# A change to a kernel

A Trainium2 kernel in raw Bass. Each change is traced through the code before it is run; then its result is given, and at the end why.

## The inputs

From the reference program:

~~~python
D_MODEL = 1024
BATCH = 1
SEQ = 256
DEPTH = 2
EPS = 1e-6
BLOCK_Q = 128
D_FF = 2816
GLA_HEADS = 4
GLA_DK = 64
GLA_DV = 128
GLA_GATE_RANK = 16
GLA_GATE_NORMALIZER = 16.0
GLA_CHUNK = 64
FOX_HEADS = 8
FOX_DH = 64
DSA_HEADS = 16
DSA_DH = 64
DSA_LATENT = 256
IDX_HEADS = 8
IDX_DIM = 64
TOPK_MAX = 256
T5_BUCKETS = 32
T5_MAX_DIST = 128
N_EVEN = (DEPTH + 1) // 2
N_ODD = DEPTH // 2
EVEN_SIZES = (GLA_HEADS * GLA_DK, GLA_HEADS * GLA_DK, GLA_HEADS * GLA_DV, GLA_HEADS * GLA_DV, GLA_GATE_RANK,
              FOX_HEADS * FOX_DH, FOX_HEADS * FOX_DH, FOX_HEADS * FOX_DH, FOX_HEADS)
ODD_SIZES = (DSA_HEADS * DSA_DH, DSA_LATENT, IDX_HEADS * IDX_DIM, IDX_DIM, IDX_HEADS)
D_IN_EVEN = sum(EVEN_SIZES)
D_IN_ODD = sum(ODD_SIZES)
EVEN_SPLITS = tuple(int(v) for v in np.cumsum(EVEN_SIZES)[:-1])
ODD_SPLITS = tuple(int(v) for v in np.cumsum(ODD_SIZES)[:-1])
D_MIX_EVEN = GLA_HEADS * GLA_DV + FOX_HEADS * FOX_DH
D_MIX_ODD = DSA_HEADS * DSA_DH
N_HEADS = 8
def setup_inputs(seed=0):
    out = dict(first_inputs(seed))
    for name, value in second_inputs(seed + 1).items():
        if name != "x":
            out[name + "_2"] = value
    return out
def setup_inputs(seed=0):
    import zlib
    import numpy as np
    out = dict(_drawn_inputs(seed))
    spreads = {}
    factors = {'gla_b_gate': 5.069,
     'gla_norm_g': 3.243,
     'mla_kv_norm_g': 8.0,
     'final_norm_g': 2.691,
     'conv_dw_b_2': 7.91,
     'conv_ln_g_2': 26.032,
     'conv_ln_b_2': 24.769}
    for name, (base, spread) in spreads.items():
        noise = np.random.default_rng([zlib.crc32(name.encode()), seed]).standard_normal(out[name].shape)
        drawn = base * np.exp(spread * noise) if base else spread * noise
        out[name] = __import__('jax').numpy.asarray(drawn.astype(out[name].dtype))
    for name, factor in factors.items():
        out[name] = (out[name] * factor).astype(out[name].dtype)
    return out
~~~

## The kernel

This version passes the check below. Parts that the changes do not touch are left out, as marked.

~~~python
import math
from contextlib import ExitStack
import numpy as np
import concourse.bass as bass
from concourse import mybir
ALU = mybir.AluOpType
ACT = mybir.ActivationFunctionType
F32 = mybir.dt.float32
F32R = mybir.dt.float32r
I32 = mybir.dt.int32
P = 128
T = 256
TB = T // P
D = 1024
KT = D // P
# ... lines 16 to 24 left out
HD = 64
SCALE = HD ** -0.5
DV = 128
# ... lines 28 to 32 left out
ROT = HD // 4
ALPHA = 4 ** 0.25
RING = 4
AHEAD = 3
# ... lines 37 to 54 left out
def constants():
# ... lines 56 to 59 left out
    half = ROT // 2
# ... lines 61 to 70 left out
def laid_out(inputs):
# ... lines 72 to 78 left out
    for n, row, at in VECTORS:
# ... lines 80 to 86 left out
    small = np.zeros((P, KT, 40), np.float32)
# ... lines 88 to 98 left out
def weight_chunks(a):
# ... lines 100 to 112 left out
    ffn = [feed_forward("ffn", a["ffn_w_in"][i // 2, i % 2], a["ffn_w_out"][i // 2, i % 2]) for i in range(4)]
# ... lines 114 to 126 left out
class Signal:
    def __init__(self, sem):
        self.sem, self.first, self.times, self.total = sem, {}, {}, 0
    def plan(self, stage, times):
        self.first[stage], self.times[stage] = self.total, times
        self.total += times
    def at(self, stage, n=None):
        return self.first[stage] + (self.times[stage] if n is None else n)
def build(nc, A, out, upto=None):
    ctx = ExitStack()
    def sb(name, shape, dt=F32):
        return ctx.enter_context(nc.sbuf_tensor(name, shape, dt))
    def signal(name):
        return Signal(ctx.enter_context(nc.semaphore(name)))
    STAGES = [("rms", "rms0"), ("ffn", "ffn0"), ("rms", "rms1"), ("even", "even"), ("rms", "rms2"), ("ffn", "ffn1"),
# ... lines 142 to 146 left out
    if upto is not None:
        STAGES = STAGES[:[s for _, s in STAGES].index(upto) + 1]
    KIND = {s: k for k, s in STAGES}
    CHUNKS_OF = {"ffn": 2 * FF_STEPS + 4 * len(DOWN["ffn"]), "sq": FF2_STEPS + 4 * len(DOWN["sq"]), "even": 16, "odd": 11, "mix": 26}
    base, n_chunks = {}, 0
    for kind, s in STAGES:
        base[s] = n_chunks
# ... lines 154 to 159 left out
    xn = sb("xn", [P, KT, T])
    xx = sb("xx", [P, KT, 2, T], F32R)
    xh, xl = xx[:, :, 0, :], xx[:, :, 1, :]
# ... lines 163 to 165 left out
    rstd = sb("rstd", [P, T])
    ident = sb("ident", [P, P])
# ... lines 168 to 173 left out
    nm = sb("nm", [P, 4, 2])
    rs = sb("rs", [P, 4, 2])
    ri = sb("ri", [P, 4, 2])
    cmask = sb("cmask", [P, 384])
# ... lines 178 to 183 stand in the diff
    dots = sb("dots", [P, 2, 2])
    even_const = sb("even_const", [P, 8 * P + 3 * T])
    arena_at = -(-nc.sbuf_base // 32) * 32
    arena = sb("arena", [P, ARENA])
    hx = nc.alloc_sbuf_tensor_at("hx", [P, FF2_TILES, 2, T], F32R, offset=arena_at)
    class Carver:
        def __init__(self, at=0):
# ... lines 191 to 207 left out
    pj = c.take(12 * 512, "p (n t) -> p n t", n=12)
    glow = c.take(T)
    at_z = c.at
    zs, za, gk = c.take(2 * T), c.take(2 * T), c.take(2 * T)
    fz, fa, fsum = c.take(T), c.take(T), c.take(T)
    gs = c.take(2 * T, "p (m t) -> p m t", m=2)
# ... lines 214 to 219 left out
    keT = c.take(2 * T, "p (b m d) -> p b m d", b=2, m=2)
    state = c.take(3 * 2 * DV, "p (c m v) -> p c m v", c=3, m=2)
# ... lines 222 to 231 left out
    osq, ocol, orstd = Carver(at_z).take(4 * T), Carver(at_e).take(16, "p (r i) -> p r i", r=2), Carver(at_k).take(4 * T)
# ... lines 233 to 235 left out
    kix, wix = c.take(T), c.take(T)
# ... lines 237 to 274 left out
    psum = ctx.enter_context(nc.psum_tensor("bank", [P, 8, 512], F32))
    bank = [psum[:, i, :] for i in range(8)]
    STAT = 6
# ... lines 278 to 283 left out
    chunk_used = signal("chunk_used")
# ... lines 285 to 294 left out
    stat_made = signal("stat_made")
    gate_scaled = signal("gate_scaled")
    silu_scaled = signal("silu_scaled")
    root_made = signal("root_made")
# ... lines 299 to 310 left out
    spread = signal("spread")
    rstd_made = signal("rstd_made")
    xn_made = signal("xn_made")
# ... lines 314 to 324 left out
    proj_out = signal("proj_out")
    wsm_loaded = signal("wsm_loaded")
    small_made = signal("small_made")
    gla_pe = signal("gla_pe")
    gla_act = signal("gla_act")
    gla_dve = signal("gla_dve")
    fox_split = signal("fox_split")
    wuk_loaded = signal("wuk_loaded")
    bias_loaded = signal("bias_loaded")
    bias_scaled = signal("bias_scaled")
# ... lines 335 to 341 stand in the diff
    score_made = signal("score_made")
    ns_made = signal("ns_made")
# ... lines 344 to 365 left out
    cln_dve = signal("cln_dve")
    merged = signal("merged")
# ... lines 368 to 375 stand in the diff
            for g, n in ((sq_made, 4 if s == "rms0" else KT), (stat_made, 1), (root_made, 1), (rstd_made, 1)):
                g.plan(s, n)
            if s != "rms0":
                six_folded.plan(s, 1)
            if s != "final":
                if s not in DEFERRED:
                    xn_made.plan(s, KT)
                xh_made.plan(s, KT)
                xl_made.plan(s, KT)
            else:
# ... lines 386 to 392 stand in the diff
            xstage = s
# ... lines 394 to 400 stand in the diff
            xstage = s
            heads_of[s] = 16
# ... lines 403 to 440 left out
    def gain(s, k):
        return vec(0, V_NORM + int(s[3:]) * KT + k)
# ... lines 443 to 446 left out
    def out_bank(s, j, m):
        return bank[0 if KIND[s] == "mix" and (j, m) == (3, 0) else 2 + j % 2][:, m * T:(m + 1) * T]
# ... lines 449 to 457 stand in the diff
    M_PE = {n: i + 1 for i, n in enumerate(["small", "widx", *heads("index", 0, 4), "cstat", *heads("index", 4), *heads("K", 0, 4),
                                            *heads("V", 0, 4)])}
    M_ACT = {n: i + 1 for i, n in enumerate(["widx", "csq", *heads("relu", 0, 4), "croot", *heads("relu", 4), *heads("K", 0, 4),
# ... lines 461 to 464 left out
    SEARCH_ROUNDS = TOPK // 8
    MIX = [0, 1, 2, 3, "glu", 4, 5, "ropeq", 6, 7, "ropek", 8, 9]
# ... lines 467 to 472 stand in the diff
        return slice(HD * (h % 2), HD * (h % 2) + HD)
    def in_slots(first, h, pj=pj):
# ... lines 475 to 494 left out
    NEXT = {s: n for (_, s), (_, n) in zip(STAGES, STAGES[1:])}
# ... lines 496 to 533 left out
    def _(sp):
# ... lines 535 to 592 left out
            sp.wait_ge(x_ready.sem, x_ready.at("even"))
# ... lines 594 to 598 left out
                    sp.wait_ge(x_ready.sem, x_ready.at("ffn2"))
# ... lines 600 to 603 left out
                    sp.wait_ge(ada_summed.sem, ada_summed.at("ffn2"))
# ... lines 605 to 627 left out
    def _(pool):
# ... lines 629 to 647 left out
        for at in (0, 256):
# ... lines 649 to 662 left out
        def link(ins):
            n_step[0] += 1
            ins.then_inc(pool_step.sem, 1)
            pool.wait_ge(pool_step.sem, n_step[0])
# ... lines 667 to 730 left out
    def _(pe):
        def three(o, wa, wb, ma, mb, start, stop, **kw):
            pe.matmul(o, wa, ma, start=start, stop=False, **kw)
            pe.matmul(o, wa, mb, start=False, stop=False, **kw)
            return pe.matmul(o, wb, ma, start=False, stop=stop, **kw)
# ... lines 736 to 744 left out
        def pe_rms(s, at=bank[STAT][:, 0:T]):
# ... lines 746 to 764 left out
        def pe_ffn(s, moving):
# ... lines 766 to 800 left out
            for g, j, c, k0, n in down_chunks(s):
# ... lines 802 to 812 left out
                last.then_inc(chunk_used.sem, 1)
                if (g, j) == (3, 0) and KIND[s] == "sq":
                    pe_early(NEXT[s])
        def pe_first_chunk(s, c, moving):
            pe.wait_ge(lo_made.sem, c + 1)
            for k in range(KT):
                pe.wait_ge(xl_made.sem, xl_made.at(moving, k + 1))
                for m in range(2):
# ... lines 821 to 828 stand in the diff
                for k, m in tiles:
                    if (n, k, m) == (0, 6, 0):
                        pe_rms(moving)
                    if n == 0 and m == 0:
                        pe.wait_ge(xl_made.sem, xl_made.at(moving, k + 1))
                    last = three(bank[4 + n][:, m * T:(m + 1) * T], *tile_of(c, k, m, T), xh[:, k, :], xl[:, k, :],
# ... lines 835 to 842 stand in the diff
                    o = bank[2 + n % 2][:, m * T:(m + 1) * T]
                    if tokens_out:
                        tok = slice(m * P, (m + 1) * P)
                        col = slice(k * T, (k + 1) * T)
                        last = three(o, xh[:, k, tok], xl[:, k, tok], wh[:, c % RING, col], wl[:, c % RING, col],
                                     start=(k == 0), stop=(k == KT - 1))
                    else:
                        last = three(o, *tile_of(c, k, m, T), xh[:, k, :], xl[:, k, :], start=(k == 0), stop=(k == KT - 1))
            last.then_inc(chunk_used.sem, 1)
# ... lines 852 to 862 left out
        def pe_out(s, c0):
# ... lines 864 to 869 left out
            for j in range(2, 4):
# ... lines 871 to 885 left out
                last.then_inc(chunk_used.sem, 1)
        def pe_pairs(s):
            pairs = heads_of[s] // 2
            q, k, v, _ = att_of(s)
            c0 = base[s]
# ... lines 891 to 897 stand in the diff
                    last = three(bank[3][:, m * T:(m + 1) * T], xh[:, kk, tok], xl[:, kk, tok], wh[:, c % RING, col], wl[:, c % RING, col],
                                 start=(kk == 0), stop=(kk == KT - 1))
                if m == 1:
# ... lines 901 to 907 stand in the diff
                    pe.wait_ge(ns_made.sem, ns_made.at(s, 2 * p))
                for at, qt, kt in ((slice(0, P), slice(0, P), slice(0, P)), (slice(P, 384), slice(P, T), slice(0, T))):
                    for h in (2 * p, 2 * p + 1):
                        pe.matmul(bank[4 + h % 2][:, at], q(h)[:, qt], k(h)[:, kt], start=(at.start == 0), stop=False, skip_group_check=True)
                for h in (2 * p, 2 * p + 1):
                    b = bank[4 + h % 2]
                    pe.matmul(b[:, 0:384], selr[32:40, h, :], fhigh[32:40, :], start=False, stop=False, skip_group_check=True)
                    pe.matmul(b[:, 0:384], selr[32:40, h, :], flow[32:40, :], start=False, stop=True, skip_group_check=True).then_inc(score_made.sem, 1)
            def transposes(h):
                if h == 0:
                    pe.wait_ge(gla_dve.sem, G_DVE["o"])
# ... lines 919 to 921 left out
                for j in range(3):
                    at = slice(j * P, (j + 1) * P)
# ... lines 924 to 930 stand in the diff
                b = bank[p % 2]
                for h in (2 * p, 2 * p + 1):
                    pe.matmul(b[half(h), 0:T], v(h, 0), pt[:, h % 4, 0:T], start=True, stop=False)
                for h in (2 * p, 2 * p + 1):
                    pe.matmul(b[half(h), P:T], v(h, 1), pt[:, h % 4, T:384], start=False, stop=True).then_inc(pv_made.sem, 1)
            for i in range(pairs + 2):
                if i < pairs:
                    scores(i)
# ... lines 939 to 945 stand in the diff
                    transposes(2 * i - 1)
                if i >= 2:
                    output(i - 2)
# ... lines 949 to 966 stand in the diff
                    for b in range(TB):
                        last = pe.matmul(bank[7][:, m * T + b * P:m * T + (b + 1) * P],
                                         gk[:, b * T + m * P:b * T + (m + 1) * P], tri[:, :], start=True, stop=True)
                last.then_inc(gla_pe.sem, 1)
            def turn_keys():
                pe.wait_ge(gla_dve.sem, G_DVE["decayed"])
# ... lines 973 to 976 left out
            def scores():
                pe.wait_ge(gla_act.sem, G_ACT["keT"])
# ... lines 979 to 985 left out
                pe.wait_ge(gla_dve.sem, G_DVE["A"])
# ... lines 987 to 995 left out
                pe.wait_ge(gla_dve.sem, G_DVE["state"])
# ... lines 997 to 1007 left out
            def norm():
                pe.wait_ge(gla_act.sem, G_ACT["osq"])
# ... lines 1010 to 1012 left out
            def spread_norm():
                pe.wait_ge(gla_dve.sem, G_DVE["oinv"])
                for i in range(8):
                    last = pe.matmul(bank[4 + i // 4][:, (i % 4) * P:(i % 4 + 1) * P], ocol[:, 1, i:i + 1].broadcast_to((P, P)), ident[:, :],
                                     start=True, stop=True)
                last.then_inc(gla_pe.sem, 1)
# ... lines 1019 to 1028 stand in the diff
            pe_out(s, c0 + 12)
# ... lines 1030 to 1040 stand in the diff
                    last = pe.matmul(bank[7][:, 0:T], ones[:, :], csq[:, l * T:(l + 1) * T], start=(l == 0), stop=(l == 1))
                last.then_inc(mla_pe.sem, 1)
            def head_weights():
                pe.wait_ge(mla_dve.sem, M_DVE["small"])
                for b in range(TB):
                    last = pe.transpose(bank[6][:, b * 8:(b + 1) * 8], wix[0:8, b * P:(b + 1) * P], ident[0:8, 0:8])
                last.then_inc(mla_pe.sem, 1)
            def index(first):
                pe.wait_ge(proj_out.sem, proj_out.at(s, 2))
                for h in range(first, first + 4):
# ... lines 1051 to 1055 left out
                    last.then_inc(mla_pe.sem, 1)
            def keys():
# ... lines 1058 to 1067 left out
            def values():
# ... lines 1069 to 1075 left out
            q, k, v, _ = att_of(s)
# ... lines 1077 to 1136 left out
        def pe_mix(s, moving):
# ... lines 1138 to 1147 left out
            todo = {"ropeq": lambda: turned(X_Q), "ropek": lambda: turned(X_K)}
# ... lines 1149 to 1156 left out
            q, k, v, _ = att_of(s)
# ... lines 1158 to 1218 left out
        def pe_ln(s):
            def columns(at, src, k, start, stop):
                for b in range(TB):
                    last = pe.matmul(at[:, b:b + 1], src[:, k, b * P:(b + 1) * P], ones[:, 0:1], start=(start and b == 0), stop=stop,
                                     skip_group_check=True)
# ... lines 1224 to 1247 left out
        moving = None
        for (_, before), (kind, s) in zip([(None, None)] + STAGES, STAGES):
            if kind == "rms":
# ... lines 1251 to 1253 left out
                moving = s
# ... lines 1255 to 1260 left out
            if kind == "mod":
                moving = s
# ... lines 1263 to 1267 left out
    def _(act):
        def hi(c):
            if c >= n_chunks:
                return
            act.wait_ge(loaded[c % RING].sem, slot_filled(c))
            at = wide(c)
            act.activation(wh[:, c % RING, at], raw[:, c % RING, at], ACT.Copy).then_inc(hi_made.sem, 1)
# ... lines 1275 to 1298 left out
        def act_start():
# ... lines 1300 to 1310 left out
            for q in range(2):
                act.activation(wh[:, 1, half_chunk(q)], raw[:, 1, half_chunk(q)], ACT.Copy).then_inc(hi_made.sem, 1)
            hi(2)
        def act_rms(s):
            if s in DEFERRED:
# ... lines 1316 to 1318 left out
                fetch(ACT.Sqrt)
                late = range(6, KT)
                for k in late:
# ... lines 1322 to 1328 stand in the diff
            act_squares(s, range(6 if KIND.get(x_of[s]) == "ffn" else 0, KT))
            act_root(s, bank[STAT][:, 0:T])
            if s == "final":
                return
            for k in range(KT):
                act.wait_ge(xn_made.sem, xn_made.at(s, k + 1))
                act.activation(xh[:, k, :], xn[:, k, :], ACT.Copy).then_inc(xh_made.sem, 1)
            hi(base[s] + 2)
        def act_ffn(s):
            n_in, steps = ffn_chunks(s)
            c0 = base[s]
            def step(st):
                c = c0 + n_in * st
                mine = slice(2 * st, 2 * st + 2)
                if n_in == 1:
                    act.wait_ge(chunk_used.sem, c + 1)
# ... lines 1345 to 1366 left out
                if s == "ffn0" and st == 0:
                    act.wait_ge(c_loaded.sem, 16)
                    act.activation(csil[:, :], csil[:, :], ACT.Silu).then_inc(ada_summed.sem, 1)
# ... lines 1370 to 1372 left out
            for g, j, c, _, _ in down_chunks(s):
# ... lines 1374 to 1379 left out
                if KIND[s] == "sq" and (g, j) == (3, 0):
                    act_early_mean(NEXT[s])
                if KIND[s] == "sq" and (g, j) == (3, 1):
                    for q in range(3):
# ... lines 1384 to 1389 stand in the diff
            ins.then_inc(act_step.sem, 1)
            act.wait_ge(act_step.sem, n_step[0])
# ... lines 1392 to 1397 stand in the diff
        def act_pairs(s):
            pairs = heads_of[s] // 2
# ... lines 1400 to 1407 left out
            def evacuate(h):
                act.wait_ge(pt_made.sem, pt_made.at(s, h + 1))
                act.activation(pt[:, h % 4, :], bank[6 + h % 2][:, 0:384], ACT.Copy).then_inc(pt_out.sem, 1)
            def upper(p):
                act.wait_ge(pv_made.sem, pv_made.at(s, 2 * p + 2))
                act.activation(of_heads(s, X_TILE[s] + p)[0], bank[p % 2][:, 0:T], ACT.Copy).then_inc(xh_made.sem, 1)
            for i in range(pairs + 2):
# ... lines 1415 to 1422 left out
                if i >= 2:
                    upper(i - 2)
# ... lines 1425 to 1431 stand in the diff
            act_split_early(NEXT[s], range(0, 4))
            hi(c0 + 2 + AHEAD)
            act_split_early(NEXT[s], range(4, 6))
# ... lines 1435 to 1443 stand in the diff
            def log_sigmoid():
                act.wait_ge(gla_dve.sem, G_DVE["fabs"])
                link(act.activation(za, za, ACT.Exp, scale=-1.0))
                link(act.activation(fa[32:40, :], fa[32:40, :], ACT.Exp, scale=-1.0))
                act.activation(za, za, ACT.Ln, bias=1.0).then_inc(gla_act.sem, 1)
                act.activation(fa[32:40, :], fa[32:40, :], ACT.Ln, bias=1.0).then_inc(gla_act.sem, 1)
            def cumulated():
                act.wait_ge(gla_pe.sem, G_PE["G"])
                act.activation(gs.rearrange("p m t -> p (m t)"), bank[7][:, :], ACT.Copy).then_inc(gla_act.sem, 1)
            def decays():
                act.wait_ge(gla_act.sem, G_ACT["gs"])
                act.wait_ge(gla_dve.sem, G_DVE["fsum"])
                act.activation(fhigh[32:40, 0:P], fsum[32:40, 0:P], ACT.Copy)
                act.activation(fhigh[32:40, P:384], fsum[32:40, :], ACT.Copy).then_inc(fox_split.sem, 1)
# ... lines 1458 to 1465 left out
                act.activation(egl, gs[:, :, CH - 1::CH], ACT.Exp).then_inc(gla_act.sem, 1)
            def keys():
                act.wait_ge(gla_pe.sem, G_PE["kt"])
                act.activation(keT.rearrange("p b m d -> p (b m d)"), bank[7][:, :], ACT.Copy).then_inc(gla_act.sem, 1)
            def squares():
                act.wait_ge(gla_pe.sem, G_PE["o"])
                act.activation(osq[:, 0:512], bank[6][:, :], ACT.Square)
                act.activation(osq[:, 512:1024], bank[7][:, :], ACT.Square).then_inc(gla_act.sem, 1)
            def norm():
                act.wait_ge(gla_pe.sem, G_PE["ostat"])
                act.activation(ocol[:, 0, :], bank[4][:, 0:8], ACT.Sqrt, scale=1.0 / DV, bias=epsc[:, 0:1]).then_inc(gla_act.sem, 1)
            def spread_norm():
                act.wait_ge(gla_pe.sem, G_PE["ospread"])
                act.activation(orstd[:, 0:512], bank[4][:, :], ACT.Copy)
                act.activation(orstd[:, 512:1024], bank[5][:, :], ACT.Copy).then_inc(gla_act.sem, 1)
            def halves():
# ... lines 1482 to 1491 stand in the diff
            act_pairs(s)
            act_out(s, c0 + 12)
# ... lines 1494 to 1502 stand in the diff
            def cnorm():
                act.wait_ge(mla_pe.sem, M_PE["cstat"])
                act.activation(root[:, :], bank[7][:, 0:T], ACT.Sqrt, scale=1.0 / LAT, bias=epsc[:, 0:1]).then_inc(mla_act.sem, 1)
            def head_weights():
                act.wait_ge(mla_pe.sem, M_PE["widx"])
                act.activation(wixT.rearrange("p b h -> p (b h)"), bank[6][:, 0:16], ACT.Copy, scale=8 ** -0.5).then_inc(mla_act.sem, 1)
            def index(first):
                for h in range(first, first + 4):
                    act.wait_ge(mla_pe.sem, M_PE[f"index{h}"])
                    if h >= 2:
                        act.wait_ge(mla_dve.sem, M_DVE[f"scored{h - 2}"])
                    act.activation(rl[:, h % 2, :], bank[QUAD[h % 4]][:, 0:384], ACT.Relu, scale=SCALE).then_inc(mla_act.sem, 1)
            def keys():
                for g in range(4):
                    act.wait_ge(mla_pe.sem, M_PE[f"K{g}"])
                    act.activation(KTm[:, 2 * g:2 * g + 2, :].rearrange("p m t -> p (m t)"), bank[KEY_BANKS[g]][:, :], ACT.Copy).then_inc(mla_act.sem, 1)
            def values():
                act.wait_ge(bias_loaded.sem, 16)
                act.activation(bias8, bias8, ACT.Copy, scale=8.0).then_inc(bias_scaled.sem, 1)
# ... lines 1522 to 1528 stand in the diff
            csquares()
            index(0)
# ... lines 1531 to 1664 left out
    def _(dve):
# ... lines 1666 to 1677 left out
        both = rstd[:, :].unsqueeze(1).broadcast_to((P, 2, T))
        def out_of(s, n, b):
            dve.wait_ge(chunk_used.sem, base[s] + n + 1)
            dve.tensor_tensor(pj[:, n, :].rearrange("p (m t) -> p m t", m=2), bank[b].rearrange("p (m t) -> p m t", m=2), both,
                              ALU.mult).then_inc(proj_out.sem, 1)
# ... lines 1683 to 1691 left out
        def dve_start():
            for q in range(4):
                dve_split("rms0", (2 * q, 2 * q + 1))
                dve.wait_ge(first_hi.sem, q + 1)
                dve.tensor_tensor(wl[:, 0, quarter(q)], raw[:, 0, quarter(q)], wh[:, 0, quarter(q)].bitcast(F32),
                                  ALU.subtract).then_inc(first_lo.sem, 1)
            for q in range(2):
                dve.tensor_tensor(xn[:, 2 * q:2 * q + 2, :], x[:, 2 * q:2 * q + 2, :], x[:, 2 * q:2 * q + 2, :], ALU.mult).then_inc(first_sq.sem, 1)
            for q in range(2):
                dve.wait_ge(hi_made.sem, q + 1)
                dve.tensor_tensor(wl[:, 1, half_chunk(q)], raw[:, 1, half_chunk(q)], wh[:, 1, half_chunk(q)].bitcast(F32),
                                  ALU.subtract).then_inc(lo_made.sem, 1)
            lo(2)
        def dve_rms(s):
# ... lines 1706 to 1710 left out
            if x_of[s] in ADA_OF:
                dve_ada(x_of[s])
                if x_of[s] in ("ffn1", "ffn3"):
# ... lines 1714 to 1720 stand in the diff
            if s == "final":
                return
            dve.wait_ge(rstd_made.sem, rstd_made.at(s))
            for k in range(KT):
                scaled(xn, gain(s, k), k).then_inc(xn_made.sem, 1)
# ... lines 1726 to 1737 left out
        def scaled(dst, gain, k, rstd=rstd[:, :]):
# ... lines 1739 to 1750 left out
        def dve_ffn(s):
# ... lines 1752 to 1797 left out
            for g, j, c, _, _ in down_chunks(s):
                if j == len(DOWN[KIND[s]]) - 1:
                    for m in range(2):
# ... lines 1801 to 1805 left out
                        else:
                            if k == 6:
                                dve.wait_ge(late_moved.sem, late_moved.at(NEXT[s]))
                            dve.scalar_tensor_tensor(out=x[:, k, :], in0=bank[2 * (g % 2) + m][:, 0:T], scalar=ada(int(s[2:]), 5, k, 1), in1=x[:, k, :],
                                                     op0=ALU.mult, op1=ALU.add).then_inc(left_added.sem, 1)
                        scale = 0.5 if KIND[s] == "ffn" else ada(int(s[2:]), 5, k, 1)
# ... lines 1812 to 1814 left out
                if c < last:
                    lo(c + AHEAD)
                if g >= 1 and j == 1:
# ... lines 1818 to 1823 stand in the diff
        n_step = [0]
        def link(ins):
            n_step[0] += 1
            ins.then_inc(dve_step.sem, 1)
            dve.wait_ge(dve_step.sem, n_step[0])
        def dve_pairs(s, halves=None):
# ... lines 1830 to 1870 left out
        def dve_out(s, c0):
            for j in range(4):
                dve.wait_ge(chunk_used.sem, c0 + j + 1)
# ... lines 1874 to 1877 left out
                if j in (1, 2):
                    dve_split(NEXT[s], range(0, 4) if j == 1 else range(4, 6))
        def dve_even(s):
            c0 = base[s]
# ... lines 1882 to 1889 stand in the diff
                dve.scalar_tensor_tensor(out=fa[32:40, :], in0=fz[32:40, :], scalar=-1.0, in1=fz[32:40, :], op0=ALU.mult,
                                         op1=ALU.max).then_inc(gla_dve.sem, 1)
            def log_sigmoid():
                dve.wait_ge(gla_act.sem, G_ACT["lnf"])
                dve.scalar_tensor_tensor(out=gk, in0=zs, scalar=0.0, in1=za, op0=ALU.min, op1=ALU.subtract).then_inc(gla_dve.sem, 1)
                link(dve.scalar_tensor_tensor(out=fz[32:40, :], in0=fz[32:40, :], scalar=0.0, in1=fa[32:40, :], op0=ALU.min,
                                              op1=ALU.subtract))
                dve.tensor_tensor_scan(fsum[32:40, :], onesT[32:40, :], fz[32:40, :], 0.0, ALU.mult, ALU.add).then_inc(gla_dve.sem, 1)
            def decayed():
                dve.wait_ge(gla_act.sem, G_ACT["decays"])
                dve.wait_ge(proj_out.sem, proj_out.at(s, 2))
# ... lines 1901 to 1903 left out
                dve.tensor_tensor(flat(ke), pj[:, E_K, :], flat(eke), ALU.mult).then_inc(gla_dve.sem, 1)
                dve.wait_ge(gla_dve.sem, G_DVE["decayed"])
                link(dve.memset(AT[:, :, :], 0.0))
                rows = slice(32, 40)
# ... lines 1908 to 1912 left out
                dve.wait_ge(gla_pe.sem, G_PE["A"])
# ... lines 1914 to 1918 left out
            def states():
                dve.wait_ge(gla_pe.sem, G_PE["kv"])
                kv = lambda ch, m: bank[6 + ch % 2][:, (ch // 2) * T + m * P:(ch // 2) * T + (m + 1) * P]
# ... lines 1922 to 1928 left out
                last.then_inc(gla_dve.sem, 1)
            def norm():
                dve.wait_ge(gla_act.sem, G_ACT["oroot"])
                dve.reciprocal(ocol[:, 1, :], ocol[:, 0, :]).then_inc(gla_dve.sem, 1)
            def spread_norm():
                dve.wait_ge(gla_act.sem, G_ACT["orstd"])
# ... lines 1935 to 1940 left out
                dve.tensor_tensor(o4, o4, pj[:, E_G:E_G + 2, :].rearrange("p a (b t) -> p a b t", b=2), ALU.mult).then_inc(gla_dve.sem, 1)
            def halves():
                o4 = osq.rearrange("p (b a t) -> p a b t", a=2, b=2)
                dve.wait_ge(xh_made.sem, xh_made.at(s, 1))
# ... lines 1945 to 1952 stand in the diff
            dve_pairs(s, halves)
            dve_out(s, c0 + 12)
        def dve_odd(s):
            c0 = base[s]
            dve.wait_ge(ada_summed.sem, ada_summed.at("ffn2"))
            blocks = (slice(0, P), slice(P, 384))
# ... lines 1959 to 1966 stand in the diff
                for l in range(2):
                    last = dve.scalar_tensor_tensor(out=cT[:, l, :], in0=pj[:, O_C, l * T:(l + 1) * T], scalar=vec(0, V_MLA + l),
                                                    in1=crstd, op0=ALU.mult, op1=ALU.mult)
                last.then_inc(mla_dve.sem, 1)
            def index(first):
                for h in range(first, first + 4):
                    dve.wait_ge(mla_act.sem, M_ACT[f"relu{h}"])
                    if h > 0:
                        dve.wait_ge(mla_dve.sem, M_DVE[f"scored{h - 1}"])
# ... lines 1976 to 1998 left out
            dve.wait_ge(rstd_made.sem, rstd_made.at("rms4"))
# ... lines 2000 to 2072 left out
        def dve_mix(s):
# ... lines 2074 to 2114 left out
            todo = {"glu": gated, "ropeq": lambda: rope(X_Q), "ropek": lambda: rope(X_K)}
# ... lines 2116 to 2233 left out
        for (_, before), (kind, s) in zip([(None, None)] + STAGES, STAGES):
# ... lines 2235 to 2265 left out
~~~

## The check

Each version is built for the chip and then run in the instruction-level simulator with its race detector on. The run must end, and the outputs must be finite and agree with the reference within bounds. A version can fail by a data race, a semaphore race, a deadlock, NaN or inf, wrong values, a read of memory that it has not written, or a refusal by the build. The simulator fills memory that was never written with NaN and refuses most reads of bytes that still belong to an earlier tile. The race detector takes semaphore waits and drains, with what follows from them, as order. Queue order serves between TensorE's matmuls and transposes, except in the row-tile case below; on another engine it does not order a compute instruction's write after an earlier compute instruction's read, whatever the distance. It also counts as data races, when nothing orders them, two engines on one PSUM bank and 32-partition quadrant, reads included; two matmuls from different row tiles of one tiling mode into one bank and quadrant; and two Pool instructions in which different Q7 cores both read or both write the same 16 partitions, the cores being counted from each operand's start partition. A wait on an engine's compute instruction covers its earlier compute instructions. Most reads of SBUF or PSUM bytes last written under another tensor's name are refused, padding included.

## Change 1, to the kernel above

~~~diff
--- before.py
+++ after.py
@@ -178,6 +178,9 @@
     tri = sb("tri", [P, P])
     trib = sb("trib", [P, P], I32)
     wsm = sb("wsm", [P, KT, HD + 8])
+    wsh = sb("wsh", [P, KT, HD + 8], F32R)
+    wsl = sb("wsl", [P, KT, HD + 8], F32R)
+    tokr = sb("tokr", [P, TB])
     bfox = sb("bfox", [P, 1])
     csil = sb("csil", [P, D])
     vecA = sb("vecA", [P, V_FFNB + 2 * KT - V_FINAL])
@@ -335,7 +338,11 @@
     mla_pe = signal("mla_pe")
     mla_act = signal("mla_act")
     mla_dve = signal("mla_dve")
-    raw_made = signal("raw_made")
+    small_hi = signal("small_hi")
+    small_lo = signal("small_lo")
+    values_out = signal("values_out")
+    tokens_pe = signal("tokens_pe")
+    tokens_made = signal("tokens_made")
     bm_made = signal("bm_made")
     dve_step = signal("dve_step")
     act_step = signal("act_step")
@@ -368,8 +375,9 @@
     cen_made = signal("cen_made")
     ln_made = signal("ln_made")
     stored = signal("stored")
+    VALUES = (2, 3, 10, 11)
     x_of, xstage, heads_of = {}, "in", {}
-    DEFERRED = [r for (k, r), (n, _) in zip(STAGES, STAGES[1:]) if k == "rms" and n in ("ffn", "odd")]
+    DEFERRED = [r for (k, r), (n, _) in zip(STAGES, STAGES[1:]) if k == "rms" and n in ("ffn", "even", "odd")]
     for kind, s in STAGES:
         x_of[s] = xstage
         if kind == "rms":
@@ -386,7 +394,8 @@
                 x_ready.plan(s, KT)
                 xstage = s
         if kind == "even":
-            proj_out.plan(s, 12)
+            proj_out.plan(s, 12 - len(VALUES))
+            values_out.plan(s, len(VALUES))
             xh_made.plan(s, 1 + 4)
             xl_made.plan(s, 1 + 4)
             x_ready.plan(s, 4)
@@ -394,7 +403,6 @@
             heads_of[s] = 8
         if kind == "odd":
             proj_out.plan(s, 7)
-            raw_made.plan(s, KT)
             xh_made.plan(s, 8)
             xl_made.plan(s, 8)
             x_ready.plan(s, 4)
@@ -449,9 +457,10 @@
     def residual(s, row):
         return vec(0, row) if s == STAGES[-1][1] else vecA[:, row - V_FINAL:row - V_FINAL + 1]
     G_PE = {n: i + 1 for i, n in enumerate(["z", "G", "kt", "A", "kv", "o", "ostat", "ospread"])}
-    G_ACT = {n: i + 1 for i, n in enumerate(["glow", "z", "lnz", "lnf", "gs", "decays", "keT", "osq", "oroot", "orstd"])}
-    G_DVE = {n: i + 1 for i, n in enumerate(["fz", "zabs", "fabs", "gk", "fsum", "decayed", "A", "state", "oinv", "o"])}
-    EVEN = ["small", 0, "z", 1, "gk", 2, "G", 3, "decay", 4, 5, "kt", 6, "A", 7, "kv", 8, "o", 9, "norm", 10, "spread"]
+    G_ACT = {n: i + 1 for i, n in enumerate(["z", "lnz", "lnf", "gs", "decays", "keT", "osq", "oroot", "orstd"])}
+    G_DVE = {n: i + 1 for i, n in enumerate(["glow", "fz", "zabs", "fabs", "gk", "fsum", "decayed", "A", "state", "oinv", "o"])}
+    SMALL = {"ffn0": (1, 4, 40), "ffn2": (2, 5, HD + 8)}
+    EVEN = [0, "small", 1, "z", 2, "gk", 3, "G", "decay", 4, 5, "kt", 6, "A", 7, "kv", 8, "o", 9, "norm", 10, "spread"]
     E_K, E_Q, E_V, E_G, F_Q, F_K, F_V = 0, 1, 2, 4, 6, 8, 10
     def heads(name, first=0, last=8):
         return [f"{name}{h}" for h in range(first, last)]
@@ -467,6 +476,11 @@
     X_Q, X_K, X_V, X_GA, X_GC = 4, 6, 8, 10, 14
     TAPS_PER_STEP = 5
     ROPE_STEPS = 2 + 2 * 9
+    def evacuated(engine, s, n):
+        values = sum(v < n for v in VALUES) if s == "even" else 0
+        engine.wait_ge(proj_out.sem, proj_out.at(s, n - values))
+        if values:
+            engine.wait_ge(values_out.sem, values_out.at(s, values))
     def ada(l, part, k, plus_one=0):
         return adaT[:, l, plus_one, part * KT + k:part * KT + k + 1]
     def half(h):
@@ -821,8 +835,13 @@
                     last = three(bank[2][:, m * T:(m + 1) * T], *tile_of(c, k, m, T), xh[:, k, :], xl[:, k, :],
                                  start=(k == 0 and m == 0), stop=(k == KT - 1), skip_group_check=True)
             last.then_inc(chunk_used.sem, 1)
-        def pe_first_two(s, c0, moving):
-            for n in range(2):
+        def pe_small(s, o, rows):
+            pe.wait_ge(small_lo.sem, SMALL[s][0])
+            for k in range(KT):
+                last = three(o, wsh[:, k, 0:rows], wsl[:, k, 0:rows], xh[:, k, :], xl[:, k, :], start=(k == 0), stop=(k == KT - 1))
+            return last
+        def pe_first_two(s, c0, moving, parts=(0, 1)):
+            for n in parts:
                 c = c0 + n
                 pe.wait_ge(lo_made.sem, c + 1)
                 tiles = [(k, m) for k in range(KT) for m in range(2)] if n == 0 else [(k, m) for m in range(2) for k in range(KT)]
@@ -835,8 +854,8 @@
                                  start=(k == 0 and (m == 0 or n == 1)), stop=(k == KT - 1), skip_group_check=True)
                 last.then_inc(chunk_used.sem, 1)
         def pe_chunk(s, n, c, tokens_out):
-            if n >= 2:
-                pe.wait_ge(proj_out.sem, proj_out.at(s, n - 1))
+            if n >= (4 if s == "even" else 2):
+                evacuated(pe, s, n - 1)
             pe.wait_ge(lo_made.sem, c + 1)
             for m in range(2):
                 for k in range(KT):
@@ -891,7 +910,7 @@
             def last_values(m):
                 c = c0 + F_V + 1
                 pe.wait_ge(lo_made.sem, c + 1)
-                pe.wait_ge(proj_out.sem, proj_out.at(s, F_V))
+                evacuated(pe, s, F_V)
                 tok = slice(m * P, (m + 1) * P)
                 for kk in range(KT):
                     col = slice(kk * T, (kk + 1) * T)
@@ -901,7 +920,7 @@
                     last.then_inc(chunk_used.sem, 1)
             def scores(p):
                 if p == 0:
-                    pe.wait_ge(proj_out.sem, proj_out.at(s, F_K + 2))
+                    evacuated(pe, s, F_K + 2)
                     pe.wait_ge(gla_act.sem, G_ACT["orstd"])
                     pe.wait_ge(fox_split.sem, 2)
                 else:
@@ -924,7 +943,7 @@
                     last = pe.transpose(bank[6 + h % 2][:, at], pr[:, h % 4, at], ident[:, :])
                 last.then_inc(pt_made.sem, 1)
             def output(p):
-                pe.wait_ge(proj_out.sem, proj_out.at(s, F_V + 1 + p // 2))
+                evacuated(pe, s, F_V + 1 + p // 2)
                 pe.wait_ge(pt_out.sem, pt_out.at(s, 2 * p + 2))
                 if p >= 2:
                     pe.wait_ge(xl_made.sem, xl_made.at(s, XL_FIRST[s] + p - 1))
@@ -939,7 +958,7 @@
                 if i < 2:
                     last_values(i)
                 elif i < 4:
-                    pe.wait_ge(proj_out.sem, proj_out.at(s, F_V + i - 1))
+                    evacuated(pe, s, F_V + i - 1)
                     out_part(s, c0 + 12, range(0, 4), i - 2)
                 if 1 <= i <= pairs:
                     transposes(2 * i - 2)
@@ -949,18 +968,19 @@
         def pe_even(s, moving):
             c0 = base[s]
             def small():
+                pe_small("ffn0", bank[7][0:40, T:2 * T], 40).then_inc(small_made.sem, 1)
+            def z():
                 pe.wait_ge(wsm_loaded.sem, 16 * 4)
-                for k in range(KT):
-                    pe.wait_ge(xn_made.sem, xn_made.at(moving, k + 1))
-                    last = pe.matmul(bank[STAT][0:40, 0:T], wsm[:, k, 0:40], xn[:, k, :], start=(k == 0), stop=(k == KT - 1))
-                last.then_inc(small_made.sem, 1)
-            def z():
-                pe.wait_ge(gla_act.sem, G_ACT["glow"])
+                pe.wait_ge(gla_dve.sem, G_DVE["fz"])
                 for b in range(TB):
                     o = bank[7][:, b * T:(b + 1) * T]
                     pe.matmul(o, glow[0:16, b * P:(b + 1) * P], wgate[0:16, :], start=True, stop=False)
                     last = pe.matmul(o, ones[0:1, :], bgate[0:1, :], start=False, stop=True)
                 last.then_inc(gla_pe.sem, 1)
+                for b in range(TB):
+                    last = pe.matmul(bank[STAT][:, b:b + 1], rstd[:, b * P:(b + 1) * P], ident[:, 0:1], start=(b == 0), stop=True,
+                                     skip_group_check=True)
+                last.then_inc(tokens_pe.sem, 1)
             def cumulate():
                 pe.wait_ge(gla_dve.sem, G_DVE["gk"])
                 for m in range(2):
@@ -1019,10 +1039,10 @@
             todo = {"small": small, "z": z, "G": cumulate, "kt": turn_keys, "A": scores, "kv": chunk_states,
                     "o": outputs, "norm": norm, "spread": spread_norm}
             for step in EVEN:
-                if step == 0:
-                    pe_first_chunk(s, c0, moving)
+                if step in (0, 1):
+                    pe_first_two(s, c0, moving, (step,))
                 elif isinstance(step, int):
-                    pe_chunk(s, step, c0 + step, step in (2, 3, 10, 11))
+                    pe_chunk(s, step, c0 + step, step in VALUES)
                 elif step in todo:
                     todo[step]()
             pe_pairs(s)
@@ -1030,11 +1050,7 @@
         def pe_odd(s, moving):
             c0 = base[s]
             def small():
-                pe.wait_ge(wsm_loaded.sem, 16 * 5)
-                for k in range(KT):
-                    pe.wait_ge(raw_made.sem, raw_made.at(s, k + 1))
-                    last = pe.matmul(bank[6][0:HD + 8, 0:T], wsm[:, k, :], xn[:, k, :], start=(k == 0), stop=(k == KT - 1))
-                last.then_inc(mla_pe.sem, 1)
+                pe_small("ffn2", bank[7][0:HD + 8, T:2 * T], HD + 8).then_inc(mla_pe.sem, 1)
             def cnorm():
                 pe.wait_ge(mla_act.sem, M_ACT["csq"])
                 for l in range(2):
@@ -1322,7 +1338,7 @@
                     act_split(s, k)
                 act_squares(s, late)
                 hi(base[s] + 2)
-                if NEXT[s] == "odd":
+                if NEXT[s] in ("even", "odd"):
                     act_root(s, bank[STAT][:, 0:T])
                 return
             fetch(ACT.Sqrt)
@@ -1384,6 +1400,10 @@
                         act_square(NEXT[s], q)
                 if s == "ffn1" and (g, j) == (0, 1):
                     act_rope()
+                if s in SMALL and (g, j) == (0, 1):
+                    _, parts, n = SMALL[s]
+                    act.wait_ge(wsm_loaded.sem, 16 * parts)
+                    act.activation(wsh[:, :, 0:n], wsm[:, :, 0:n], ACT.Copy).then_inc(small_hi.sem, 1)
         n_step = [0]
         def link(ins):
             n_step[0] += 1
@@ -1392,6 +1412,13 @@
         def act_out_of(s, n, c, func=ACT.Copy, pj=pj):
             act.wait_ge(chunk_used.sem, c + 1)
             act.activation(pj[:, n, :], bank[2 + n % 2][:, :], func).then_inc(proj_out.sem, 1)
+        def act_values(s, n, c):
+            act.wait_ge(chunk_used.sem, c + 1)
+            act.wait_ge(tokens_made.sem, 1)
+            for m in range(2):
+                at = slice(m * T, (m + 1) * T)
+                last = act.activation(pj[:, n, at], bank[2 + n % 2][:, at], ACT.Identity, scale=tokr[:, m:m + 1])
+            last.then_inc(values_out.sem, 1)
         def act_chunk(s, n, c, func=ACT.Copy, pj=pj):
             act_out_of(s, n, c, func, pj)
             hi(c + AHEAD)
@@ -1425,7 +1452,8 @@
                 if beside:
                     hi(base[s] + n + AHEAD)
                 if s == "even" and i == 1:
-                    act_chunk(s, F_V + 1, base[s] + F_V + 1)
+                    act_values(s, F_V + 1, base[s] + F_V + 1)
+                    hi(base[s] + F_V + 1 + AHEAD)
         def act_out(s, c0):
             hi(c0 + AHEAD)
             hi(c0 + 1 + AHEAD)
@@ -1435,9 +1463,6 @@
         def act_even(s):
             c0 = base[s]
             act.wait_ge(ada_summed.sem, ada_summed.at("ffn0"))
-            def small():
-                act.wait_ge(small_made.sem, 1)
-                act.activation(glow[0:16, :], bank[STAT][0:16, 0:T], ACT.Copy).then_inc(gla_act.sem, 1)
             def z():
                 act.wait_ge(gla_pe.sem, G_PE["z"])
                 act.activation(zs, bank[7][:, :], ACT.Copy).then_inc(gla_act.sem, 1)
@@ -1482,10 +1507,15 @@
                 act.wait_ge(gla_dve.sem, G_DVE["o"])
                 act.activation(ex[:, 0:4, 0, :].rearrange("p (a b) t -> p a b t", b=2), osq.rearrange("p (b a t) -> p a b t", a=2, b=2),
                                ACT.Copy).then_inc(xh_made.sem, 1)
-            todo = {"small": small, "z": z, "gk": log_sigmoid, "G": cumulated, "decay": decays, "kt": keys, "o": squares, "norm": norm, "spread": spread_norm, "halves": halves}
+            todo = {"z": z, "gk": log_sigmoid, "G": cumulated, "decay": decays, "kt": keys, "o": squares, "norm": norm, "spread": spread_norm, "halves": halves}
             for step in EVEN:
                 if isinstance(step, int):
-                    act_chunk(s, step, c0 + step, ACT.Silu if step in (E_G, E_G + 1) else ACT.Copy)
+                    if step in VALUES:
+                        act_values(s, step, c0 + step)
+                    hi(c0 + step + AHEAD)
+                    if step in (E_G, E_G + 1):
+                        act.wait_ge(proj_out.sem, proj_out.at(s, step - 1))
+                        act.activation(pj[:, step, :], pj[:, step, :], ACT.Silu)
                 elif step in todo:
                     todo[step]()
             halves()
@@ -1494,9 +1524,6 @@
         def act_odd(s):
             c0 = base[s]
             act.wait_ge(ada_summed.sem, ada_summed.at("ffn2"))
-            def gained():
-                for k in range(KT):
-                    act.activation(xn[:, k, :], x[:, k, :], ACT.Identity, scale=gain("rms4", k)).then_inc(raw_made.sem, 1)
             def csquares():
                 act.wait_ge(proj_out.sem, proj_out.at(s, O_C + 1))
                 act.activation(csq, pj[:, O_C, :], ACT.Square).then_inc(mla_act.sem, 1)
@@ -1522,7 +1549,6 @@
                 for g in range(4):
                     act.wait_ge(mla_pe.sem, M_PE[f"V{g}"])
                     act.activation(Vm[:, g // 2, (g % 2) * 512:(g % 2 + 1) * 512], bank[QUAD[g]][:, :], ACT.Copy).then_inc(mla_act.sem, 1)
-            gained()
             hi(c0 + AHEAD)
             hi(c0 + 1 + AHEAD)
             head_weights()
@@ -1714,7 +1740,7 @@
                     dve_fold(int(x_of[s] == "ffn3"))
             if s in DEFERRED:
                 lo(base[s] + 2)
-                if NEXT[s] == "odd":
+                if NEXT[s] in ("even", "odd"):
                     dve_root(s)
                 return
             dve_root(s)
@@ -1818,6 +1844,10 @@
                     dve_split(NEXT[s], range(2 * g - 2, 2 * g))
                 if KIND[s] == "sq" and (g, j) == (3, 0):
                     dve_early(NEXT[s])
+                if s in SMALL and (g, j) == (0, 1):
+                    n = SMALL[s][2]
+                    dve.wait_ge(small_hi.sem, SMALL[s][0])
+                    dve.tensor_tensor(wsl[:, :, 0:n], wsm[:, :, 0:n], wsh[:, :, 0:n].bitcast(F32), ALU.subtract).then_inc(small_lo.sem, 1)
                 d = len(DOWN["ffn"]) * g + j
                 if KIND[s] == "ffn" and d in ADA_AFTER:
                     ada_dots(s, ADA_AFTER[d])
@@ -1882,8 +1912,12 @@
             dve.wait_ge(ada_summed.sem, ada_summed.at("ffn0"))
             def small():
                 dve.wait_ge(small_made.sem, 1)
-                dve.tensor_scalar(fz[32:40, :], bank[STAT][32:40, 0:T], bfox[32:40, 0:1], None, ALU.add).then_inc(gla_dve.sem, 1)
+                dve.tensor_tensor(glow[0:16, :], bank[7][0:16, T:2 * T], rstd[0:16, :], ALU.mult).then_inc(gla_dve.sem, 1)
+                link(dve.tensor_tensor(fz[32:40, :], bank[7][32:40, T:2 * T], rstd[32:40, :], ALU.mult))
+                dve.tensor_scalar(fz[32:40, :], fz[32:40, :], bfox[32:40, 0:1], None, ALU.add).then_inc(gla_dve.sem, 1)
             def z():
+                dve.wait_ge(tokens_pe.sem, 1)
+                dve.tensor_copy(tokr[:, :], bank[STAT][:, 0:TB]).then_inc(tokens_made.sem, 1)
                 dve.wait_ge(gla_dve.sem, G_DVE["fz"])
                 dve.wait_ge(gla_act.sem, G_ACT["z"])
                 dve.scalar_tensor_tensor(out=za, in0=zs, scalar=-1.0, in1=zs, op0=ALU.mult, op1=ALU.max).then_inc(gla_dve.sem, 1)
@@ -1945,8 +1979,11 @@
                 dve.tensor_tensor(ex[:, 0:4, 1, :].rearrange("p (a b) t -> p a b t", b=2), o4,
                                   ex[:, 0:4, 0, :].rearrange("p (a b) t -> p a b t", b=2).bitcast(F32), ALU.subtract).then_inc(xl_made.sem, 1)
             todo = {"small": small, "z": z, "gk": log_sigmoid, "decay": decayed, "A": scores, "kv": states, "norm": norm, "spread": spread_norm, "halves": halves}
+            dve.wait_ge(rstd_made.sem, rstd_made.at("rms1"))
             for step in EVEN:
                 if isinstance(step, int):
+                    if step not in VALUES:
+                        out_of(s, step, (4 if step < 2 else 2) + step % 2)
                     lo(c0 + step + AHEAD)
                 elif step in todo:
                     todo[step]()
@@ -1959,8 +1996,8 @@
             def small():
                 dve.wait_ge(mla_pe.sem, M_PE["small"])
                 for at in (half(0), half(1)):
-                    dve.tensor_tensor(kix[at, :], bank[6][half(0), 0:T], rstd[half(0), :], ALU.mult)
-                dve.tensor_tensor(wix[0:8, :], bank[6][HD:HD + 8, 0:T], rstd[HD:HD + 8, :], ALU.mult).then_inc(mla_dve.sem, 1)
+                    dve.tensor_tensor(kix[at, :], bank[7][half(0), T:2 * T], rstd[half(0), :], ALU.mult)
+                dve.tensor_tensor(wix[0:8, :], bank[7][HD:HD + 8, T:2 * T], rstd[HD:HD + 8, :], ALU.mult).then_inc(mla_dve.sem, 1)
             def cnorm():
                 dve.wait_ge(mla_act.sem, M_ACT["croot"])
                 link(dve.reciprocal(crstd, root[:, :]))
~~~

### Trace

1. Hunks in order.
- Buffers: `wsh`, `wsl` (F32R, 8×72) and `tokr` [128,2].
- Signals: `raw_made` goes; `small_hi`, `small_lo`, `values_out`, `tokens_pe`, `tokens_made` come.
- `VALUES = (2, 3, 10, 11)`; the rms before "even" joins `DEFERRED`.
- Plans: `proj_out` 8 and `values_out` 4 for even; the `raw_made` plan goes.
- `G_ACT` loses "glow", `G_DVE` gains it; `SMALL` is new; `EVEN` is reordered; `evacuated` is new.
- PE: `pe_small`, `pe_first_two(parts)`, `pe_chunk` waits, pair waits, `z` with two token matmuls into bank 6, odd `small` moved to bank 7.
- ACT: root for even, `wsh` split, `act_values`, in-place Silu, no `gained`.
- DVE: root for even, `wsl` split, `glow`/`fz` scaled, `tokr` copy, `out_of` for non-values, odd `small` reading bank 7.

2. Counts. Non-value chunks are 0, 1, 4..9, so 8; values are 4. `evacuated(pe, s, 3)` at chunk 4 asks `proj_out` 2 and `values_out` 1: chunks 0, 1, 2, which frees bank 2. Chunk 5 asks `evacuated(4)`: 2 and 2. Chunk 10 asks `evacuated(9)`: chunks 0..8, 7 and 2, and bank 2 last held chunk 8. `last_values` asks 10: 8 and 2, so chunk 9 has left bank 3. `scores(0)` asks 10. `output` asks 11 (values 3) for p=0,1 and 12 (values 4) for p=2,3. `out_part` asks 11, then 12. Each matches its producer.

3. Could two increments meet one wait? `proj_out` was ACT's in even; now DVE's `out_of` raises all eight. `values_out` is raised only in `act_values`. `G_ACT` starts with z, and ACT no longer increments for glow. DVE raises 1 on `glow` and 2 on the final `fz`. Closed.

4. Banks for chunks 0 to 3. Parts 0 and 1 fill banks 4 and 5, read by `out_of(s, step, (4 if step < 2 else 2) + step % 2)`. Chunks 2 and 3 use banks 2 and 3, last written by the ffn's g=3. Is their evacuation ordered? Part 0 waits on `xl_made` for every k, and those splits come from x after it was updated. Chunks 2 and 3 follow part 0 on PE, and chunk 4 is gated. Part 1 runs m-major with `start` at k=0 of each m; the second start clears bits of a finished half, which is harmless because the Trainium skill (PSUM) says only bits are cleared, not data.

5. The small product. `pe_small` has no `xl_made` wait, but in even it follows part 0, which waited for all eight tiles. It writes `bank[7][0:40, T:2T]`. DVE reads it after `small_made`; PE's `z` overwrites bank 7 only after `G_DVE["fz"]` = 2. In odd, the old product used bank 6 columns 0:T, the statistic's place, and depended on ACT's `gained` after `act_root`, so it stood after the statistic inside part 0; the exact call is left out. PE `head_weights` waits for M_DVE small before the later bank 7 `cstat` write. No bank conflict.

6. The small weights. ACT writes `wsh` after `wsm_loaded`, DVE subtracts after `small_hi`, and PE waits for `small_lo` 1 then 2. Columns 0:40, then 0:72, are both written before being read. The second write follows the even stage and its waits. `wsm` reload lines are left out; an sp wait on `small_made` would cover both new readers, since PE's small waited for `small_lo`. Could ACT at ffn2 (0,1) wait for a fifth load which sp issues too late? The sp lines are left out, so this stays a residual risk.

7. Token column. `rstd[:, b*P:(b+1)*P]` as stationary with `ident[:,0:1]` gives rstd of partition 0 at token m, one column per block. Only b=0 has start; column 1's bits are cleared by that start, so b=1 overwrites. This agrees with the skill's PSUM rule on a matmul without `first_mm`. PE knows rstd is written, because DVE's fz follows `dve.wait_ge(rstd_made.sem, ...)`. ACT's root read bank 6 before rstd existed. DVE copies after `tokens_pe`, ACT reads `tokr` after `tokens_made`. Value chunks have tokens of block m on partitions, and `scale=tokr[:, m:m+1]` scales columns m*T:(m+1)*T. Correct values. The next bank 6 writer, the `A` products, follows DVE steps later than the copy.

8. In-place Silu. At step 4 ACT waits `proj_out.at(s, 3)`: chunks 0, 1, 4. At step 5, 4. DVE later multiplies by `pj[:, E_G:E_G+2]` after `G_ACT["orstd"]`, which is later on ACT and covers the Silu. Closed.

9. Weight ring. `hi(c0+4)` at step 1 writes slot c0%4 with no `chunk_used` wait on ACT any more. Does anything order it after chunk 0? `hi` itself waits only for `loaded`. The odd stage issues `hi(c0 + AHEAD)` and `hi(c0 + 1 + AHEAD)` after a root that is met midway in chunk 0 and, before this change, after `gained`, which waits for nothing. The same slot reuse must therefore be ordered through the load there, since the accepted race check covers it. Sp's wait is left out, so the evidence is indirect but specific. DVE's `lo` in even had no `chunk_used` wait of its own before; it now gains one at most steps.

10. Deadlock by hand. DVE: rms root waits for ACT's root, which waits for PE's statistic at (0,6,0); the remaining splits k=6,7 precede the root on both engines in the deferred path (ACT printed, DVE partly left out). Then out 0, lo(c0+3), small, out 1, lo(c0+4), z: token copy, then `G_ACT["z"]`. PE: part 0, small, part 1 (lo of c0+1 is earlier), z after fz, chunk 2 (lo(c0+2) in rms). ACT: hi, hi, z, then values 2 after `tokens_made`, hi(c0+5). DVE step 2's lo(c0+5) waits for that, which chunk 2 allows. PE G needs gk; ACT's "gk" precedes its step 3. Step 5: ACT's Silu needs DVE's out 5, DVE's needs PE chunk 5, PE needs chunks 0..3 out. "kt": PE needs `decayed`, DVE's step before 4. "A" and "kv" follow in the same order. Last: `last_values(1)` at i=1, ACT takes chunk 11 at i=1, PE needs it at i=3. No cycle.

11. Operands. `glow` and `fz` each read PSUM and one SBUF tensor, starting in equal quadrants (0 or 32). `fz` is written, linked by `dve_step`, then read. ACT Identity from PSUM with a [P,1] scale is legal. The `xh` tiles carry the gain on the deferred path, else the odd projections would already be wrong. `wsh` and `wsl` take 4608 bytes per partition; the total cannot be formed.

12. No printed line gives a failure. The riskiest new accesses are the unguarded `hi` in even, closed by the odd precedent, and the `wsm_loaded` wait moved into ffn0 and ffn2, whose sp side is left out. A late fifth load would hang; a leftover helper tied to the old rms1 path is the other doubt. The printed waits favour a pass.

Verdict before the run: it passes the check (chance of passing: 71 in 100).

### Result

The version passed the check. It also gave the right result on a Trainium2 chip.

## Why change 1 passed

A near version failed with a data race:

~~~text
PsumBankConflict: PSUM bank conflict (core 0): PE WRITE(bank) and the earlier Activation READ(bank) both use PSUM bank 6, partitions 0-31, and nothing orders them: the earlier instruction is Activation instruction #415 and engine PE is only synchronized with Activation instructions through #413.
Prior Instruction I-13597 : ACT Activation wait:S[stat_made]>=5 out=[dt.float32@root_set:[[256, 128], [1, 256]]] in=[dt.float32@bank_set+3072:[[4096, 128], [1, 256]], dt.float32@epsc_set:[[2, 128], [1, 1]], 0.0009765625, 0] func=ActivationFunctionType.Sqrt  update:S[root_made]++1
[cut]
~~~

From that version to this one:

~~~diff
--- before.py
+++ after.py
@@ -1051,5 +1051,5 @@
             c0 = base[s]
             def small():
-                pe_small("ffn2", bank[6][0:HD + 8, 0:T], HD + 8).then_inc(mla_pe.sem, 1)
+                pe_small("ffn2", bank[7][0:HD + 8, T:2 * T], HD + 8).then_inc(mla_pe.sem, 1)
             def cnorm():
                 pe.wait_ge(mla_act.sem, M_ACT["csq"])
@@ -1997,6 +1997,6 @@
                 dve.wait_ge(mla_pe.sem, M_PE["small"])
                 for at in (half(0), half(1)):
-                    dve.tensor_tensor(kix[at, :], bank[6][half(0), 0:T], rstd[half(0), :], ALU.mult)
-                dve.tensor_tensor(wix[0:8, :], bank[6][HD:HD + 8, 0:T], rstd[HD:HD + 8, :], ALU.mult).then_inc(mla_dve.sem, 1)
+                    dve.tensor_tensor(kix[at, :], bank[7][half(0), T:2 * T], rstd[half(0), :], ALU.mult)
+                dve.tensor_tensor(wix[0:8, :], bank[7][HD:HD + 8, T:2 * T], rstd[HD:HD + 8, :], ALU.mult).then_inc(mla_dve.sem, 1)
             def cnorm():
                 dve.wait_ge(mla_act.sem, M_ACT["croot"])
~~~

The easiest place to break was the odd stage's small product. In the kernel before the change it also wrote bank 6, columns 0:T, where `act_root(s, bank[STAT][:, 0:T])` reads the statistic. What protected it was `raw_made`: `act_odd` ran `gained()` later on ACT than that root, PE waited for it, and a wait on an engine's compute instruction covers its earlier compute instructions.

The change removes `gained` and its waits. `small_lo` is met from DVE during the feed-forward, before this root, so it does not replace them. The near version kept bank 6, and the message reports exactly that pair: PE's write against ACT's Sqrt #415, with PE synchronized only through #413. The Sqrt's scale 0.0009765625 is 1/1024, and it updates `root_made`. The message names only the engine of the write, but `pe_small` is the only PE write that the differing lines move, and with it moved the version passed.

The passing version writes `bank[7][0:HD + 8, T:2 * T]`, so product and root share no bank. The rule is the check's and the PSUM page's: two engines on one bank and quadrant need order. In even, the token matmuls do use bank 6, but after `G_DVE["fz"]`, which follows DVE's `rstd_made` wait.

The trace in hindsight. The forecast was right. Step 5 decided it: it saw the old product in the statistic's bank, its dependence on `gained`, and the move to bank 7. It did not say that deleting `raw_made` would have left bank 6 unordered, and step 12 ranked the `hi` ring reuse as riskier. Steps 6, 9 and 10 rested partly on left-out lines: the sp loads, the ring's load guard and `dve_root`. The pass settles, for the check, the fifth `wsm` load (no hang), the ring reuse and the space for `wsh` and `wsl`; the chip result was right as well.

To carry over. When a change deletes a producer and its semaphore wait, list what that wait also ordered on the producer's engine, here a root reading the same PSUM bank, and find either a new order or a different bank.
